# Start of the MLP stage's first matmul group relative to the end of the norm stage, with the wait lists that norm_part returns

A Trainium2 kernel in raw Bass, reviewed for correctness before it was run.

## The reference

~~~python
import math
import jax, jax.numpy as jnp
from jax import lax
import numpy as np
D_MODEL = 1024
BATCH = 1
SEQ = 1024
DEPTH = 1
DEC_BATCH = 8
DEC_SEQ = 8
PAST_LEN = 4096
PAGE_SIZE = 128
HEAD_DIM = 64
N_ATT_HEADS = 8
ATT_BRANCHES = ((128, 1), (512, 4), (2048, 16))
MAX_WINDOW = 2048
ROPE_THETA = 500000.0
ROPE_DIM = HEAD_DIM // 4
N_RET_HEADS = 4
RET_QK_DIM = 64
RET_V_DIM = 128
RET_THETA = 10000.0
RET_CHUNK = 128
ATT_WIDTH = N_ATT_HEADS * HEAD_DIM
RET_QK_WIDTH = N_RET_HEADS * RET_QK_DIM
RET_V_WIDTH = N_RET_HEADS * RET_V_DIM
MIX_WIDTH = ATT_WIDTH + RET_V_WIDTH
IN_WIDTH = 3 * ATT_WIDTH + 2 * RET_QK_WIDTH + 2 * RET_V_WIDTH
D_FF = 4 * D_MODEL
EPS = 1e-6
kernel_name = 'hybrid_dilated_attn_retention_decode_step'
F32 = jnp.float32
def _rms(x):
    x32 = x.astype(F32)
    return (x32 * lax.rsqrt(jnp.mean(x32 * x32, axis=-1, keepdims=True) + EPS)).astype(x.dtype)
def _adaln(c, w, b, n):
    mod = jnp.dot(jax.nn.silu(c), w) + b
    return jnp.split(mod[:, None, :], n, axis=-1)
def _partial_rope(x, pos):
    half = ROPE_DIM // 2
    inv = ROPE_THETA ** (-jnp.arange(0, ROPE_DIM, 2, dtype=F32) / ROPE_DIM)
    ang = pos.astype(F32)[:, None] * inv[None, :]
    cos = jnp.cos(ang)[None, :, None, :]
    sin = jnp.sin(ang)[None, :, None, :]
    x32 = x.astype(F32)
    x1 = x32[..., :half]
    x2 = x32[..., half:ROPE_DIM]
    out = jnp.concatenate([x1 * cos - x2 * sin, x2 * cos + x1 * sin, x32[..., ROPE_DIM:]], axis=-1)
    return out.astype(x.dtype)
def _ret_rotate(x, pos):
    inv = RET_THETA ** (-jnp.linspace(0.0, 1.0, RET_QK_DIM // 2, dtype=F32))
    ang = pos.astype(F32)[:, None] * inv[None, :]
    cos = jnp.cos(ang)[None, :, None, :]
    sin = jnp.sin(ang)[None, :, None, :]
    xr = x.astype(F32).reshape(x.shape[:-1] + (RET_QK_DIM // 2, 2))
    x1, x2 = xr[..., 0], xr[..., 1]
    return jnp.stack([x1 * cos - x2 * sin, x2 * cos + x1 * sin], axis=-1).reshape(x.shape)
def _project(z, w_in, pos):
    B, T, _ = z.shape
    p = jnp.dot(z, w_in)
    o1 = ATT_WIDTH
    o2 = o1 + ATT_WIDTH
    o3 = o2 + ATT_WIDTH
    o4 = o3 + RET_QK_WIDTH
    o5 = o4 + RET_QK_WIDTH
    o6 = o5 + RET_V_WIDTH
    qa, ka, va, qr, kr, vr, gr = jnp.split(p, [o1, o2, o3, o4, o5, o6], axis=-1)
    qa = _partial_rope(qa.reshape(B, T, N_ATT_HEADS, HEAD_DIM), pos)
    ka = _partial_rope(ka.reshape(B, T, N_ATT_HEADS, HEAD_DIM), pos)
    va = va.reshape(B, T, N_ATT_HEADS, HEAD_DIM)
    qr = _ret_rotate(qr.reshape(B, T, N_RET_HEADS, RET_QK_DIM), pos)
    kr = _ret_rotate(kr.reshape(B, T, N_RET_HEADS, RET_QK_DIM), pos) * (RET_QK_DIM ** -0.5)
    vr = vr.reshape(B, T, N_RET_HEADS, RET_V_DIM).astype(F32)
    return qa, ka, va, qr, kr, vr, gr
def _masked_softmax(s, valid):
    s = jnp.where(valid, s, -jnp.inf)
    m = jnp.max(s, axis=-1, keepdims=True)
    p = jnp.exp(s - m)
    l = jnp.sum(p, axis=-1, keepdims=True)
    return p / l, (m + jnp.log(l))[..., 0]
def _dilated_branch_prompt(q, k, v, window, dil):
    B, S, H, Dh = q.shape
    n = window // dil
    M = S // dil
    nb = -(-M // n)
    pad = nb * n - M
    def blocks(t):
        t = t.reshape(B, M, dil, H, Dh).transpose(0, 2, 1, 3, 4)
        t = jnp.pad(t, ((0, 0), (0, 0), (0, pad), (0, 0), (0, 0)))
        return t.reshape(B, dil, nb, n, H, Dh)
    def with_prev(t):
        prev = jnp.pad(t, ((0, 0), (0, 0), (1, 0), (0, 0), (0, 0), (0, 0)))[:, :, :nb]
        return jnp.concatenate([prev, t], axis=3)
    qb = blocks(q)
    kw = with_prev(blocks(k))
    vw = with_prev(blocks(v))
    s = jnp.einsum('brcqhd,brckhd->brchqk', qb, kw).astype(F32) * (HEAD_DIM ** -0.5)
    qi = jnp.arange(n)[:, None]
    kj = jnp.arange(2 * n)[None, :]
    dist = qi + n - kj
    kg = jnp.arange(nb)[:, None, None] * n - n + kj[None]
    valid = (dist[None] >= 0) & (dist[None] <= n) & (kg >= 0)
    p, lse = _masked_softmax(s, valid[None, None, :, None])
    o = jnp.einsum('brchqk,brckhd->brcqhd', p, vw.astype(F32))
    o = o.reshape(B, dil, nb * n, H, Dh)[:, :, :M].transpose(0, 2, 1, 3, 4).reshape(B, S, H, Dh)
    lse = lse.transpose(0, 1, 2, 4, 3).reshape(B, dil, nb * n, H)[:, :, :M]
    lse = lse.transpose(0, 2, 1, 3).reshape(B, S, H)
    return o, lse
def _dilated_branch_sample(q, k_all, v_all, L, window, dil):
    T = q.shape[1]
    n = window // dil
    idx = L + jnp.arange(T)[:, None] - dil * jnp.arange(n + 1)[None, :]
    valid = idx >= 0
    idxc = jnp.maximum(idx, 0)
    kg = k_all[:, idxc]
    vg = v_all[:, idxc]
    s = jnp.einsum('bqhd,bqkhd->bhqk', q, kg).astype(F32) * (HEAD_DIM ** -0.5)
    p, lse = _masked_softmax(s, valid[None, None])
    o = jnp.einsum('bhqk,bqkhd->bqhd', p, vg.astype(F32))
    return o, lse.transpose(0, 2, 1)
def _combine(outs, lses):
    w = jax.nn.softmax(jnp.stack(lses, axis=0), axis=0)
    return jnp.sum(w[..., None] * jnp.stack(outs, axis=0), axis=0)
def _retention(q, k, v, state0):
    B, T, H, dk = q.shape
    dv = v.shape[-1]
    chunk = math.gcd(T, RET_CHUNK)
    nc = T // chunk
    log_g = jnp.log1p(-jnp.exp2(-5.0 - jnp.arange(H, dtype=F32)))
    i = jnp.arange(chunk, dtype=F32)
    rel = i[:, None] - i[None, :]
    dmask = jnp.where(rel[None] >= 0, jnp.exp(jnp.maximum(rel, 0.0)[None] * log_g[:, None, None]), 0.0)
    qc = q.reshape(B, nc, chunk, H, dk)
    kc = k.reshape(B, nc, chunk, H, dk)
    vc = v.reshape(B, nc, chunk, H, dv)
    s = jnp.einsum('bnqhd,bnkhd->bnhqk', qc, kc) * dmask
    inner = jnp.einsum('bnhqk,bnkhe->bnqhe', s, vc)
    d_in = jnp.exp((chunk - 1.0 - i)[:, None] * log_g[None, :])
    d_out = jnp.exp((i + 1.0)[:, None] * log_g[None, :])
    kv = jnp.einsum('bnkhd,bnkhe->nbhde', kc * d_in[:, :, None], vc)
    g_chunk = jnp.exp(chunk * log_g)[None, :, None, None]
    def step(st, kv_c):
        return g_chunk * st + kv_c, st
    s_final, s_prev = lax.scan(step, state0, kv)
    cross = jnp.einsum('bnqhd,nbhde->bnqhe', qc * d_out[:, :, None], s_prev)
    return (inner + cross).reshape(B, T, H, dv), s_final
def _ret_out(o, g, gain):
    B, T = o.shape[:2]
    mu = jnp.mean(o, axis=-1, keepdims=True)
    var = jnp.mean(jnp.square(o - mu), axis=-1, keepdims=True)
    on = ((o - mu) * lax.rsqrt(var + EPS)).reshape(B, T, RET_V_WIDTH) * gain
    return jax.nn.silu(g.astype(F32)) * on
def _mlp(z, w1, w2):
    return jnp.dot(jnp.square(jax.nn.relu(jnp.dot(z, w1))), w2)
def _prompt_layer(x, c, w_ada, b_ada, w_in, ret_gain, w_out, w_ff1, w_ff2):
    B, S, _ = x.shape
    pos = jnp.arange(S, dtype=jnp.int32)
    sh_a, sc_a, g_a, sh_f, sc_f, g_f = _adaln(c, w_ada, b_ada, 6)
    z = _rms(x) * (1 + sc_a) + sh_a
    qa, ka, va, qr, kr, vr, gr = _project(z, w_in, pos)
    outs, lses = [], []
    for window, dil in ATT_BRANCHES:
        o, lse = _dilated_branch_prompt(qa, ka, va, window, dil)
        outs.append(o)
        lses.append(lse)
    att = _combine(outs, lses).reshape(B, S, ATT_WIDTH)
    state0 = jnp.zeros((B, N_RET_HEADS, RET_QK_DIM, RET_V_DIM), F32)
    ret, state = _retention(qr, kr, vr, state0)
    mix = jnp.concatenate([att, _ret_out(ret, gr, ret_gain)], axis=-1).astype(x.dtype)
    x = x + g_a * jnp.dot(mix, w_out)
    x = x + g_f * _mlp(_rms(x) * (1 + sc_f) + sh_f, w_ff1, w_ff2)
    keep = min(MAX_WINDOW, S)
    return x, ka[:, S - keep:], va[:, S - keep:], state
def _sample_layer(x, c, ck, cv, st, w_ada, b_ada, w_in, ret_gain, w_out, w_ff1, w_ff2):
    DB, T, _ = x.shape
    L = ck.shape[1]
    pos = PAST_LEN + jnp.arange(T, dtype=jnp.int32)
    sh_a, sc_a, g_a, sh_f, sc_f, g_f = _adaln(c, w_ada, b_ada, 6)
    z = _rms(x) * (1 + sc_a) + sh_a
    qa, ka, va, qr, kr, vr, gr = _project(z, w_in, pos)
    k_all = jnp.concatenate([ck.astype(ka.dtype), ka], axis=1)
    v_all = jnp.concatenate([cv.astype(va.dtype), va], axis=1)
    outs, lses = [], []
    for window, dil in ATT_BRANCHES:
        o, lse = _dilated_branch_sample(qa, k_all, v_all, L, window, dil)
        outs.append(o)
        lses.append(lse)
    att = _combine(outs, lses).reshape(DB, T, ATT_WIDTH)
    ret, state = _retention(qr, kr, vr, st.astype(F32))
    mix = jnp.concatenate([att, _ret_out(ret, gr, ret_gain)], axis=-1).astype(x.dtype)
    x = x + g_a * jnp.dot(mix, w_out)
    x = x + g_f * _mlp(_rms(x) * (1 + sc_f) + sh_f, w_ff1, w_ff2)
    return x, ka, va, state
def _final_norm(x, c, w, b):
    sh, sc = _adaln(c, w, b, 2)
    return _rms(x) * (1 + sc) + sh
def setup_inputs(seed: int = 0) -> dict:
    key = jax.random.key(seed)
    ks = jax.random.split(key, 16)
    cache_len = min(MAX_WINDOW, PAST_LEN)
    def nrm(k, shape, s):
        return jax.random.normal(k, shape, F32) * s
    return {
        'x_prompt': nrm(ks[0], (BATCH, SEQ, D_MODEL), 1.0),
        'x_sample': nrm(ks[1], (DEC_BATCH, DEC_SEQ, D_MODEL), 1.0),
        'c_prompt': nrm(ks[2], (BATCH, D_MODEL), 1.0),
        'c_sample': nrm(ks[3], (DEC_BATCH, D_MODEL), 1.0),
        'cache_k': nrm(ks[4], (DEPTH, DEC_BATCH, cache_len, N_ATT_HEADS, HEAD_DIM), 1.0),
        'cache_v': nrm(ks[5], (DEPTH, DEC_BATCH, cache_len, N_ATT_HEADS, HEAD_DIM), 1.0),
        'state_ret': nrm(ks[6], (DEPTH, DEC_BATCH, N_RET_HEADS, RET_QK_DIM, RET_V_DIM), 1.0),
        'w_ada': nrm(ks[7], (DEPTH, D_MODEL, 6 * D_MODEL), 0.5 * D_MODEL ** -0.5),
        'b_ada': nrm(ks[8], (DEPTH, 6 * D_MODEL), 0.02),
        'w_in': nrm(ks[9], (DEPTH, D_MODEL, IN_WIDTH), D_MODEL ** -0.5),
        'ret_gain': 1.0 + nrm(ks[10], (DEPTH, RET_V_WIDTH), 0.02),
        'w_out': nrm(ks[11], (DEPTH, MIX_WIDTH, D_MODEL), MIX_WIDTH ** -0.5),
        'w_ff1': nrm(ks[12], (DEPTH, D_MODEL, D_FF), D_MODEL ** -0.5),
        'w_ff2': nrm(ks[13], (DEPTH, D_FF, D_MODEL), D_FF ** -0.5),
        'w_ada_f': nrm(ks[14], (D_MODEL, 2 * D_MODEL), 0.5 * D_MODEL ** -0.5),
        'b_ada_f': nrm(ks[15], (2 * D_MODEL,), 0.02),
    }
def reference(x_prompt, x_sample, c_prompt, c_sample, cache_k, cache_v, state_ret,
              w_ada, b_ada, w_in, ret_gain, w_out, w_ff1, w_ff2, w_ada_f, b_ada_f):
    xp, xs = x_prompt, x_sample
    kp_l, vp_l, sp_l, ks_l, vs_l, ss_l = [], [], [], [], [], []
    for l in range(DEPTH):
        xp, kp, vp, sp = _prompt_layer(xp, c_prompt, w_ada[l], b_ada[l], w_in[l], ret_gain[l],
                                       w_out[l], w_ff1[l], w_ff2[l])
        xs, ksn, vsn, ssn = _sample_layer(xs, c_sample, cache_k[l], cache_v[l], state_ret[l],
                                          w_ada[l], b_ada[l], w_in[l], ret_gain[l],
                                          w_out[l], w_ff1[l], w_ff2[l])
        kp_l.append(kp)
        vp_l.append(vp)
        sp_l.append(sp)
        ks_l.append(ksn)
        vs_l.append(vsn)
        ss_l.append(ssn)
    y_prompt = _final_norm(xp, c_prompt, w_ada_f, b_ada_f)
    y_sample = _final_norm(xs, c_sample, w_ada_f, b_ada_f)
    return (y_prompt, y_sample, jnp.stack(kp_l), jnp.stack(vp_l), jnp.stack(sp_l),
            jnp.stack(ks_l), jnp.stack(vs_l), jnp.stack(ss_l))
_drawn_inputs = setup_inputs
def setup_inputs(seed=0):
    import zlib
    import numpy as np
    out = dict(_drawn_inputs(seed))
    spreads = {}
    factors = {'cache_k': 3.201, 'ret_gain': 8.0}
    for name, (base, spread) in spreads.items():
        noise = np.random.default_rng([zlib.crc32(name.encode()), seed]).standard_normal(out[name].shape)
        drawn = base * np.exp(spread * noise) if base else spread * noise
        out[name] = __import__('jax').numpy.asarray(drawn.astype(out[name].dtype))
    for name, factor in factors.items():
        out[name] = (out[name] * factor).astype(out[name].dtype)
    return out
~~~

## The kernel before

This version passed the check below.

Parts that the change does not touch are left out, as marked.

~~~python
import math
from contextlib import ExitStack
import numpy as np
import concourse.bass as bass
from concourse import mybir
F32 = mybir.dt.float32
F32R = mybir.dt.float32r
ALU = mybir.AluOpType
ACT = mybir.ActivationFunctionType
ds = bass.ds
P = 128
D = 1024
KT = D // P
S = 1024
TT = S // P
DB, DS = 8, 8
NS = DB * DS
PAST = 4096
L = 2048
H, HD = 8, 64
AW = H * HD
RH, RD, RV = 4, 64, 128
IN_W = 3 * AW + 2 * RH * RD + 2 * RH * RV
CH = 512
FF = 4 * D
MOD_W = 8 * D
SH_A, SC_A, G_A, SH_F, SC_F, G_F, SH_L, SC_L = range(8)
FIRST_MODS = 2
COLUMNS_OF = {SH_A: 0, SC_A: 1, SH_F: 2, SC_F: 3}
NC = 1 + DB
LO_ROW = 32
AW_CH = 256
EPS = 1e-6
NEG = -1e30
BRANCHES = ((128, 1), (512, 4), (2048, 16))
SCALE = HD ** -0.5
OLD = 1536
KTILES = 10
NKEYS = KTILES * P + DS
GF = 256
NG = FF // GF
# ... lines 42 to 52 left out
def constants():
# ... lines 54 to 58 left out
    t = np.tile(np.arange(DS), 2 * H)
    c["bias_s"] = log_count(L + t[:, None] - keys[None, :])
    pos_p = np.arange(S)
    pos_s = PAST + np.tile(np.arange(DS), DB)
    att = 500000.0 ** (-np.arange(0, 16, 2) / 16.0)
    ret = 10000.0 ** (-np.linspace(0.0, 1.0, RD // 2, dtype=f).astype(np.float64))
    def table(fn, powers, pos, heads):
        a = fn(angles(powers, pos).astype(np.float64)).astype(f)
        return np.tile(a, (1, heads))
    def by_tile(a):
        return np.ascontiguousarray(a.reshape(TT, P, -1).transpose(1, 0, 2).reshape(P, -1))
    c["rope_p"] = np.concatenate([np.tile(by_tile(table(g, att, pos_p, 2)), (1, 2)) for g in (np.cos, np.sin)], 1)
# ... lines 71 to 95 left out
GCHUNK_S = [float(np.float32(math.exp(DS * math.log1p(-2.0 ** (-5 - h))))) for h in range(RH)]
# ... lines 97 to 108 left out
class Stage:
    used = []
    def __init__(self, nc, name, clear=False):
        self.nc, self.name, self.ctx = nc, name, ExitStack()
        if clear:
            self.ctx.callback(self.clear)
    def sb(self, name, shape, dt=F32):
        return self.ctx.enter_context(self.nc.sbuf_tensor(f"{self.name}_{name}", shape, dt))
    def sem(self, name):
        self.used.append(self.nc.alloc_semaphore(f"{self.name}_{name}"))
# ... lines 119 to 125 left out
def stage_modulation(nc, io, ps, ident, mod_p, x, xs, ss, c_parts):
    st = Stage(nc, "mod")
    CHUNKS = FIRST_MODS * D // CH
    with st.ctx:
# ... lines 130 to 141 left out
        def _(sp):
# ... lines 143 to 148 left out
            for t in range(TT):
                sp.dma_start(x[:, t, :], io["x_prompt"][0, t * P:(t + 1) * P, :]).then_inc(x_in[t], 16)
            sp.dma_start(xs[:], io["x_sample"].rearrange("b t d -> (b t) d")).then_inc(x_in[TT], 16)
            sp.wait_ge(mod_done, CHUNKS)
            sp.dma_start(io["mod"][:, 0:FIRST_MODS * D], mrow[:]).then_inc(stored, 16)
# ... lines 154 to 175 left out
        def _(dve_):
# ... lines 177 to 204 left out
            dve_.wait_ge(mod_turned, 1)
            steps.done(dve_.tensor_copy(mod_p[:, 0:FIRST_MODS, :],
                                        ps[:, 6, 0:10 * FIRST_MODS * KT].rearrange("p (m k c) -> p m k c", k=KT, c=10)[:, :, :, 0]))
            dve_.wait_ge(x_in[TT], 16)
            dve_.wait_ge(squared, TT)
            dve_.tensor_tensor_reduce(sq[0][0:NS, :], xs[:], xs[:], 1.0, 0.0, ALU.mult, ALU.add,
                                      ss[0:NS, 0, TT:TT + 1]).then_inc(squared, 1)
def load_columns(eng, io, mod_p, vectors, sem):
    for m in vectors:
        eng.dma_start(mod_p[:, COLUMNS_OF[m], :], io["mod"][0, m * D:(m + 1) * D].rearrange("(k p) -> p k", p=P),
                      allow_slow_non_contiguous=True).then_inc(sem, 16)
def load_rows(eng, io, prompt, sample, m, sem):
    if prompt is not None:
# ... lines 218 to 233 left out
def norm_part(st, block, io, ps, ident, mod_p, z_hi, z_lo, zs, sh, sc, jsh, jsc, x, xs, ss, scs, shs, zf,
              sp_extra=None, act_extra=None, pool_extra=None):
    T = {n: st.sb(f"norm_{n}", [P, 16]) for n in ("v", "r", "t", "ss")}
    s_in, dve, v_ready, root = (st.sem(n) for n in ("s_in", "dve", "v_ready", "root"))
    r_ready, xn_dve, xn_act, xs_ready, turned, zf_ready, hi_ready, lo_dve, lo_pool = (
        st.sem(n) for n in ("r_ready", "xn_dve", "xn_act", "xs_ready", "turned", "zf_ready", "hi_ready", "lo_dve", "lo_pool"))
    zs_turned, zs_hi = st.sem("zs_turned"), st.sem("zs_hi")
    units = [(h, k) for h in range(2) for k in range(KT)]
    @block.sync
    def _(sp):
        if sp_extra:
            sp_extra(sp)
        for dst, m in ((scs, sc), (shs, sh)):
            load_rows(sp, io, None, dst, m, s_in)
    def low_part(eng, u, done):
        h, k = units[u]
        cols = slice(h * CH, (h + 1) * CH)
        eng.wait_ge(hi_ready, u + 1)
        eng.tensor_tensor(z_lo[:, k, cols], zf[u % 4], z_hi[:, k, cols].bitcast(F32), ALU.subtract).then_inc(done, 1)
    @block.scalar
    def _(act):
# ... lines 255 to 261 left out
        for u, (h, k) in enumerate(units):
            act.wait_ge(zf_ready, u + 1)
            act.copy(z_hi[:, k, h * CH:(h + 1) * CH], zf[u % 4]).then_inc(hi_ready, 1)
        act.wait_ge(zs_turned, 1)
        act.copy(zs[:, :, 0:NS], ps[:, 7, :].rearrange("p (k n) -> p k n", n=NS)).then_inc(zs_hi, 1)
    @block.gpsimd
    def _(pool):
        if pool_extra:
            pool_extra(pool)
        for u in range(1, len(units), 2):
            low_part(pool, u, lo_pool)
    @block.vector
    def _(dve_):
        steps = Steps(dve_, dve)
        steps.done(dve_.tensor_scalar(mod_p[:, jsc, :], mod_p[:, jsc, :], 1.0, None, ALU.add))
        steps.then(dve_.tensor_tensor(T["ss"][:, 0:9], ss[:, 0, 0:9], ss[:, 1, 0:9], ALU.add))
        rms_rows(steps, v_ready, root, T, 9)
# ... lines 279 to 281 left out
        def sample():
            dve_.wait_ge(s_in, 16 * 16)
            steps.then(dve_.tensor_scalar(scs, scs, 1.0, None, ALU.add))
            steps.then(dve_.scalar_tensor_tensor(out=xs[:], in0=xs[:], scalar=T["r"][0:NS, 8:9], in1=scs,
                                                 op0=ALU.mult, op1=ALU.mult))
            dve_.tensor_tensor(xs[:], xs[:], shs, ALU.add).then_inc(xs_ready, 1)
        for u, (h, k) in enumerate(units):
            dve_.wait_ge(turned, u + 1)
            if u >= 4 and u % 2:
                dve_.wait_ge(lo_pool, u // 2 - 1)
            elif u >= 4:
                dve_.wait_ge(lo_dve, u // 2 - 1)
            dve_.tensor_scalar(zf[u % 4], ps[:, u % 6, :], mod_p[:, jsc, k:k + 1], mod_p[:, jsh, k:k + 1],
                               ALU.mult, ALU.add).then_inc(zf_ready, 1)
            if u == KT:
                sample()
            if u % 2:
                low_part(dve_, u - 1, lo_dve)
        dve_.wait_ge(zs_hi, 1)
        dve_.tensor_tensor(zs[:, :, NS:P], ps[:, 7, :].rearrange("p (k n) -> p k n", n=NS),
                           zs[:, :, 0:NS].bitcast(F32), ALU.subtract).then_inc(zf_ready, 1)
    @block.tensor
    def _(pe):
        for u, (h, k) in enumerate(units):
            pe.wait_ge(xn_dve, 2 * (h + 1))
            pe.wait_ge(xn_act, 2 * (h + 1))
            if u >= 6:
                pe.wait_ge(zf_ready, u - 5)
            for j in range(4):
                mm = pe.transpose(ps[:, u % 6, j * P:(j + 1) * P], x[:, 4 * h + j, k * P:(k + 1) * P], ident[:])
            mm.then_inc(turned, 1)
        pe.wait_ge(xs_ready, 1)
        for k in range(KT):
            mm = pe.transpose(ps[:, 7, k * NS:(k + 1) * NS], xs[:, k * P:(k + 1) * P], ident[0:NS, 0:NS])
        mm.then_inc(zs_turned, 1)
    n = len(units)
    return ([(hi_ready, n), (lo_dve, n // 2), (lo_pool, n // 2), (zs_hi, 1), (zf_ready, n + 1)],
            [(turned, n // 2)], [(turned, n), (zs_turned, 1)])
def wait_all(eng, waits):
    for sem, count in waits:
        eng.wait_ge(sem, count)
def stage_projection(nc, io, ps, ident, mod_p, z_hi, z_lo, zs, x, xs_room, ss, c_parts):
    st = Stage(nc, "inp")
    w_dram, out = io["w_in"], io["proj"]
    NCH = IN_W // CH
    OUTS = TT + 1
    BANKS, ROWS = 6, 2
    QUARTERS = 4
    quarter = lambda q: slice(q * KT // QUARTERS, (q + 1) * KT // QUARTERS)
    ADA = (6 - FIRST_MODS) * D // AW_CH
    PIECES = ADA + 2 * D // AW_CH
    PER = PIECES // NCH
    assert PIECES == NCH * PER and 2 * PER == TT
    with st.ctx:
        raw = [x[:, s * TT // 2:(s + 1) * TT // 2, :].rearrange("p t (a c) -> p (t a) c", c=CH) for s in range(2)]
        w_hi = [st.sb(f"whi{s}", [P, KT, CH], F32R) for s in range(2)]
        w_lo = [st.sb(f"wlo{s}", [P, KT, CH], F32R) for s in range(2)]
        row = [st.sb(f"row{s}", [P, CH]) for s in range(ROWS)]
        room = st.sb("room", [P, 2 * KT * AW_CH])
        a_hi, a_lo = (st.sb(n, [P, KT, AW_CH], F32R) for n in ("a_hi", "a_lo"))
        a_raw = [room[:, s * KT * AW_CH:(s + 1) * KT * AW_CH].rearrange("p (k c) -> p k c", k=KT) for s in range(2)]
        a_row = [xs_room[0:NC, s * AW_CH:(s + 1) * AW_CH] for s in range(2)]
        a_low = [xs_room[0:NC, (2 + s) * AW_CH:(3 + s) * AW_CH] for s in range(2)]
        raw_in = [[st.sem(f"raw_in{s}_{q}") for q in range(QUARTERS)] for s in range(2)]
        raw_free, w_free, w_hi_done, made, bank_free, a_hi_done, a_ready, a_made, a_low_done, added, a_sum = (
            st.sem(n) for n in ("raw_free", "w_free", "w_hi_done", "made", "bank_free", "a_hi_done", "a_ready", "a_made",
                                "a_low_done", "added", "a_sum"))
        row_free = [st.sem(f"row_free{s}") for s in range(ROWS)]
        a_in, stored = ([st.sem(f"{n}{s}") for s in range(2)] for n in ("a_in", "stored"))
        wv = w_dram.rearrange("o (k p) n -> p (o k) n", p=P)
        ada = io["w_ada"].rearrange("o (k p) n -> p (o k) n", p=P)
        ada_f = io["w_ada_f"].rearrange("(k p) n -> p k n", p=P)
        xs = xs_room[0:NS, :]
        scs, shs = room[0:NS, 0:D], room[0:NS, D:2 * D]
        zf = [room[:, 2 * D + u * CH:2 * D + (u + 1) * CH] for u in range(4)]
        block = st.block()
        z_ready, half_read, x_read = norm_part(st, block, io, ps, ident, mod_p, z_hi, z_lo, zs, SH_A, SC_A, 0, 1, x, xs, ss,
                                               scs, shs, zf)
        def load_weights(eng, i, s):
            eng.wait_ge(raw_free, QUARTERS * (2 * i + s) + QUARTERS)
            for q in range(QUARTERS):
                eng.dma_start(raw[s][:, quarter(q), :],
                              wv[:, quarter(q), ds(i * 2 * CH + s * CH, CH)]).then_inc(raw_in[s][q], 16)
        @block.sync
        def _(sp):
            def load(s, w, b, col):
                sp.dma_start(a_raw[s], w[:, :, ds(col, AW_CH)]).then_inc(a_in[s], 16)
                sp.dma_start(a_row[s], b[ds(col, AW_CH)].partition_broadcast(NC)).then_inc(a_in[s], 16)
            def store(t, s, col):
                sp.wait_ge(a_sum, t + 1)
                sp.dma_start(io["mod"][:, ds(col, AW_CH)], a_row[s]).then_inc(stored[s], 16)
            first, last = FIRST_MODS * D, 6 * D
            sp.sem_inc(raw_free, 2 * QUARTERS)
            wait_all(sp, half_read)
            load_weights(sp, 0, 0)
            wait_all(sp, x_read)
            load_weights(sp, 0, 1)
            wait_all(sp, z_ready)
            load(0, ada_f, io["b_ada_f"], 0)
            load(1, ada_f, io["b_ada_f"], AW_CH)
# ... lines 382 to 432 left out
        def _(pe):
            pe.sem_inc(w_free, 2)
            wait_all(pe, z_ready)
            with pe.Fori(0, NCH // 2) as i:
                for s in range(2):
                    for o in range(OUTS):
# ... lines 439 to 441 left out
                        if o < TT:
                            parts = ((z_hi, w_hi), (z_hi, w_lo), (z_lo, w_hi))
                            cols = slice(o * P, (o + 1) * P)
                        else:
                            parts = ((zs, w_hi), (zs, w_lo))
                            cols = slice(0, P)
                        for k in range(KT):
                            if o == 0 and k % (KT // QUARTERS) == 0:
                                pe.wait_ge(raw_free, QUARTERS * (2 * i + s) + 2 * QUARTERS + k // (KT // QUARTERS) + 1)
                            for a, (z, w) in enumerate(parts):
                                mm = pe.matmul(bank, z[:, k, cols], w[s][:, k, :], start=(k == 0 and a == 0),
                                               stop=(k == KT - 1 and a == len(parts) - 1))
                        mm.then_inc(made, 1)
                        if o % 2 and o < TT:
                            j = o // 2
                            t = PER * (2 * i + s) + j
                            pe.wait_ge(a_ready, t + 1)
                            pe.wait_ge(added, t + 1)
                            for k in range(KT):
                                for a, w in enumerate((a_hi, a_lo)):
                                    mm = pe.matmul(ps[0:NS, 6 + j % 2, 0:AW_CH], c_parts[:, k, :], w[:, k, :],
                                                   start=(k == 0 and a == 0), stop=(k == KT - 1 and a == 1))
                            mm.then_inc(a_made, 1)
                    pe.wait_ge(made, i * 2 * OUTS + (s + 1) * OUTS)
                    pe.sem_inc(w_free, 1)
        @block.scalar
        def _(act):
            def high_piece(t, s, turn):
                act.wait_ge(a_in[s], 32 * turn + 32)
                act.copy(a_hi[:], a_raw[s]).then_inc(a_hi_done, 1)
            def chunk(i, s, more_weights=True, last=False):
                if more_weights:
                    load_weights(act, i + 1, s)
                for o in range(OUTS):
# ... lines 476 to 480 left out
                    act.dma_start(out[o * P:(o + 1) * P, ds(i * 2 * CH + s * CH, CH)],
                                  row[n % ROWS][:]).then_inc(row_free[n % ROWS], 16)
                    if o % 2 and o < TT:
                        j = o // 2
                        t = PER * (2 * i + s) + j
                        act.wait_ge(a_made, t + 1)
                        act.copy(a_low[j % 2], ps[LO_ROW:LO_ROW + NC, 6 + j % 2, 0:AW_CH]).then_inc(a_low_done, 1)
                        if not (last and j == PER - 1):
                            high_piece(t + 1, (j + 1) % 2, PER * i + (PER * s + j + 1) // 2)
            wait_all(act, z_ready)
            act.sem_inc(bank_free, BANKS)
            for r in range(ROWS):
                act.sem_inc(row_free[r], 16)
            high_piece(0, 0, 0)
            with act.Fori(0, NCH // 2 - 1) as i:
                for s in range(2):
                    chunk(i, s)
            chunk(NCH // 2 - 1, 0, more_weights=False)
            chunk(NCH // 2 - 1, 1, more_weights=False, last=True)
            for r in range(ROWS):
                act.wait_ge(row_free[r], 16 * (NCH * OUTS // ROWS) + 16)
def banks(ps, first, n):
    return ps[:, first:first + n, :].rearrange("p b c -> p (b c)")
def stage_prompt_attention(nc, io, ps, ident, mix_hi, mix_lo):
    st = Stage(nc, "att", clear=True)
    UNITS = 2 * TT
    HALF = HD // 8
# ... lines 508 to 741 left out
def stage_prompt_retention(nc, io, ps, ident, mix_hi, mix_lo):
    st = Stage(nc, "ret")
    W2 = 2 * RV
    with st.ctx:
# ... lines 746 to 775 left out
        QC, KC, VC, GC = 3 * AW, 3 * AW + RH * RD, 3 * AW + 2 * RH * RD, 3 * AW + 2 * RH * RD + RH * RV
        even_odd = lambda x: x.rearrange("p t (j e) -> p t j e", e=2)
        by_chunk = lambda x: x.rearrange("p (t c) -> p t c", t=TT)
        Q_BANK, K_BANK, KV_BANK = 6, 0, 4
        O_BANK = (2, KV_BANK)
        T_BANK = (Q_BANK, K_BANK)
# ... lines 782 to 992 left out
def stage_sample_heads(nc, io, ps, ident, mix_s, q_blocks, kT_new, K, k_in):
    st = Stage(nc, "smp", clear=True)
    QC, VC, GC = 3 * AW, 3 * AW + 2 * RH * RD, 3 * AW + 2 * RH * RD + RH * RV
# ... lines 996 to 1144 left out
def stage_sample_attention(nc, io, ps, ident, mix_s, q_blocks, kT_new, K, k_in):
    st = Stage(nc, "cache")
    CHUNKS = ((0, 4), (4, 4), (8, 2))
    PAIRS = DB // 2
    with st.ctx:
        bias = st.sb("bias", [P, NKEYS])
        V = [st.sb(f"V{b}", [P, KTILES, AW]) for b in range(2)]
# ... lines 1152 to 1169 left out
        def _(sp):
            def keys(i, b):
                sp.wait_ge(k_free, 2 * i + b - 1)
                load_cached(sp, io, "cache_k", K[b], k_in[b], 2 * i + b)
            def values(i, b, first=False):
                if not first:
                    sp.wait_ge(v_free, 2 * i + b - 1)
# ... lines 1177 to 1191 left out
        def _(pe):
# ... lines 1193 to 1233 left out
            def turn_rows(j):
# ... lines 1235 to 1237 left out
                mm.then_inc(rows_turned, 1)
            def pair(i, first=False):
                j = i - 1
                turn(i, 0)
# ... lines 1242 to 1272 left out
        def _(act):
# ... lines 1274 to 1280 left out
            def take_rows(j):
                act.wait_ge(rows_turned, j + 1)
                for h in range(0, H, 2):
                    dst, src = head_rows(j, h)
                    act.copy(dst, src).then_inc(out_act, 1)
            def pair(i, first=False):
                j = i - 1
                if not first:
# ... lines 1289 to 1309 left out
        def _(dve):
# ... lines 1311 to 1329 left out
            def take_rows(j):
                dve.wait_ge(out_act, 4 * j + 4)
                for h in range(1, H, 2):
                    dst, src = head_rows(j, h)
                    dve.tensor_copy(dst, src).then_inc(out_dve, 1)
            def pair(i, first=False):
                j = i - 1
                if not first:
# ... lines 1338 to 1351 left out
                if not first:
                    take_rows(j)
            pair(0, first=True)
            with dve.Fori(1, PAIRS) as i:
                pair(i)
# ... lines 1357 to 1362 left out
def stage_output(nc, io, ps, mod_p, mix_hi, mix_lo, mix_s, x, xs, ss):
    st = Stage(nc, "outp", clear=True)
    NCH, OUTS, BANKS = D // CH, TT + 1, 6
    QUARTERS = 4
    quarter = lambda q: slice(q * KT // QUARTERS, (q + 1) * KT // QUARTERS)
    with st.ctx:
# ... lines 1369 to 1382 left out
        def _(sp):
# ... lines 1384 to 1390 left out
            load_rows(sp, io, None, gate_s, G_A, gs_in)
            load_columns(sp, io, mod_p, (SH_F, SC_F), columns_in)
            for t in range(TT):
                sp.dma_start(x[:, t, :], io["x_prompt"][0, t * P:(t + 1) * P, :]).then_inc(x_in[t], 16)
            sp.dma_start(xs[:], io["x_sample"].rearrange("b t d -> (b t) d")).then_inc(x_in[TT], 16)
            weights(1)
            for t in range(TT):
                sp.wait_ge(added, OUTS + t + 1)
                sp.dma_start(io["x1"][t * P:(t + 1) * P, :], x[:, t, :]).then_inc(put, 16)
            sp.wait_ge(added, 2 * OUTS)
            sp.dma_start(io["x1"][S:S + NS, :], xs[:]).then_inc(put, 16)
            sp.wait_ge(put, 16 * (TT + 1))
            sp.wait_ge(columns_in, 32)
        @block.gpsimd
        def _(pool):
            pool.memset(ss[:], 0.0).then_inc(zeroed, 1)
            for c in range(NCH):
                for o in range(OUTS):
                    n = c * OUTS + o
                    dst = x[:, o, c * CH:(c + 1) * CH] if o < TT else xs[:, c * CH:(c + 1) * CH]
                    r = row[n % 2][:] if o < TT else row[n % 2][0:NS, :]
                    pool.wait_ge(gated, n + 1)
# ... lines 1413 to 1415 left out
        def _(act):
# ... lines 1417 to 1421 left out
            for c in range(NCH):
                for o in range(OUTS):
                    n = c * OUTS + o
                    if o == TT:
# ... lines 1426 to 1428 left out
                        act.wait_ge(sum_done, c + 1)
                    dst = x[:, o, c * CH:(c + 1) * CH] if o < TT else xs[:, c * CH:(c + 1) * CH]
                    rows = slice(0, P if o < TT else NS)
                    act.wait_ge(added, n + 1)
# ... lines 1433 to 1459 left out
        def _(pe):
            for c in range(NCH):
                for o in range(OUTS):
# ... lines 1463 to 1472 left out
                    for k in range(KT):
                        if o == 0 and k % (KT // QUARTERS) == 0:
                            pe.wait_ge(w_lo_done, QUARTERS * c + k // (KT // QUARTERS) + 1)
                        for a, (z, w) in enumerate(parts):
                            mm = pe.matmul(bank, z[:, k, cols], w[c][:, k, :], start=(k == 0 and a == 0),
                                           stop=(k == KT - 1 and a == len(parts) - 1))
                    mm.then_inc(made, 1)
def stage_mlp(nc, io, ps, ident, mod_p, z_hi, z_lo, zs, y, ys, ss, last_rows, last_ss):
    st = Stage(nc, "mlp")
    J = GF // P
    turned_s = lambda ps: ps[:, 4, GF:GF + J * P].rearrange("p (j n) -> p j n", n=P)[:, :, 0:NS]
    MAIN = 2 * J
    OUTS = 2 * (TT + 1)
    with st.ctx:
# ... lines 1487 to 1507 left out
            act.wait_ge(free, g + 1)
            act.copy(hi[:], raw[:]).then_inc(hi_done, 1)
        def split_lo(pool, lo, raw, hi, hi_done, ready, g):
            pool.wait_ge(hi_done, g + 1)
            pool.tensor_tensor(lo, raw[:], hi.bitcast(F32), ALU.subtract).then_inc(ready, 1)
        def load_w1(sp, g):
            sp.wait_ge(w1_ready, g + 1)
            sp.dma_start(w1_raw[:], w1v[:, :, ds(g * GF, GF)]).then_inc(w1_in, 16)
        def load_w2(sp, g):
            sp.wait_ge(w2_ready, g + 1)
            sp.dma_start(w2_raw[:], w2v[:, ds(g * J, J), :]).then_inc(w2_in, 16)
        def sp_first(sp):
            sp.sem_inc(w1_free, 1)
            sp.sem_inc(w2_free, 1)
            sp.sem_inc(w1_ready, 1)
            sp.sem_inc(w2_ready, 1)
            load_w1(sp, 0)
            load_w2(sp, 0)
        def pool_first(pool):
            split_lo(pool, w1_lo[:], w1_raw, w1_hi[:], w1_hi_done, w1_ready, 0)
        zf = [last_rows[2][:, 0:CH], last_rows[2][:, CH:2 * CH], pos[0][:], pos[1][:]]
        z_ready, _, x_read = norm_part(
            st, block, io, ps, ident, mod_p, z_hi, z_lo, zs, SH_F, SC_F, 2, 3, y, ys[0:NS, :], ss,
            last_rows[0][0:NS, :], last_rows[1][0:NS, :], zf,
            sp_extra=sp_first, pool_extra=pool_first,
            act_extra=lambda act: split_hi(act, w1_hi, w1_raw, w1_in, w1_free, w1_hi_done, 0))
        @block.sync
        def _(sp):
            wait_all(sp, z_ready)
            for dst, m in zip(last_rows, (G_F, SC_L, SH_L)):
                load_rows(sp, io, dst, None, m, rows_in)
            with sp.Fori(1, NG) as g:
                load_w1(sp, g)
                load_w2(sp, g)
            sp.wait_ge(w1_ready, NG + 1)
            for t in range(TT):
                if t >= 2:
                    sp.wait_ge(summed, t - 1)
                sp.dma_start(x1_room[:, t % 2, :], io["x1"][t * P:(t + 1) * P, :]).then_inc(x1_in[t % 2], 16)
        @block.gpsimd
        def _(pool):
            wait_all(pool, x_read)
            pool.memset(y[:], 0.0).then_inc(zeroed, 1)
            pool.memset(ys[:], 0.0).then_inc(zeroed, 1)
            pool.memset(hid_s[:], 0.0).then_inc(zeroed, 1)
            def square(g, s, u):
# ... lines 1554 to 1556 left out
                pool.tensor_tensor(x, x, x, ALU.mult).then_inc(sq_done, 1)
            def group(g, s, last=False):
                for u in range(MAIN):
                    square(g, s, u)
# ... lines 1561 to 1567 left out
            group(NG - 2, 0)
            group(NG - 1, 1, last=True)
            pool.wait_ge(rows_in, 16 * len(last_rows))
            for t in range(TT):
# ... lines 1572 to 1574 left out
        def _(act):
            def hidden(g, s, u):
                j, half = divmod(u, 2)
                act.wait_ge(sq_done, MAIN * g + u + 1)
                act.copy(h_hi[s][:, j, half * CH:(half + 1) * CH], pos[u % 2][:]).then_inc(h_hi_done, 1)
            def group(g, s, last=False):
                for u in range(MAIN):
                    act.wait_ge(made1, MAIN * g + u + 1)
                    act.wait_ge(h_ready, MAIN * g + u + 1)
                    act.activation(pos[u % 2][:], ps[:, u, :], ACT.Relu).then_inc(relu_done, 1)
                    if u == 0:
                        act.wait_ge(h_free, g + 1)
                    if u:
                        hidden(g, s, u - 1)
                hidden(g, s, MAIN - 1)
                act.wait_ge(s_made, g + 1)
                act.copy(lo_part[:], ps[NS:P, 4, 0:GF]).then_inc(s_lo, 1)
                if not last:
                    split_hi(act, w1_hi, w1_raw, w1_in, w1_free, w1_hi_done, g + 1)
                else:
                    act.wait_ge(w2_in, 16 * g + 16)
                    act.wait_ge(w1_free, g + 2)
                    act.copy(last_w2[0], w2_raw[:]).then_inc(w2_hi_done, 1)
                act.wait_ge(s_turned, g + 1)
                act.copy(hs[s][:, :, 0:NS], turned_s(ps)).then_inc(hs_hi, 1)
                if not last:
                    split_hi(act, w2_hi, w2_raw, w2_in, w2_free, w2_hi_done, g)
            with act.Fori(0, NG // 2 - 1) as i:
                for s in range(2):
                    group(2 * i + s, s)
            group(NG - 2, 0)
            group(NG - 1, 1, last=True)
            act.wait_ge(w2_ready, NG + 1)
            act.wait_ge(ss_zeroed, 1)
            sq = w2_raw[:, 0, :]
            for t in range(TT):
                act.wait_ge(summed, t + 1)
                if t:
                    act.wait_ge(squared, t)
                act.activation(sq, y[:, t, :], ACT.Square, accum_out=last_ss[:, t:t + 1]).then_inc(squared, 1)
        @block.vector
        def _(dve):
            dve.sem_inc(h_ready, 2)
            dve.sem_inc(added, 3)
            dve.sem_inc(hs_ready, 1)
            dve.wait_ge(zeroed, 3)
            dve.memset(last_ss[:], 1.0).then_inc(ss_zeroed, 1)
            def hidden(g, s):
                for u in range(MAIN):
# ... lines 1624 to 1637 left out
            def residual(t):
                dve.wait_ge(gated, t + 1)
                dve.wait_ge(x1_in[t % 2], 16 * (t // 2) + 16)
                dve.tensor_tensor(y[:, t, :], y[:, t, :], x1_room[:, t % 2, :], ALU.add).then_inc(summed, 1)
            def add(g, last=False):
                for o in range(OUTS):
                    t, c = divmod(o, 2)
                    cols = slice(c * CH, (c + 1) * CH)
                    dst = y[:, t, cols] if t < TT else ys[:, cols]
                    dve.wait_ge(made2, OUTS * g + o + 1)
                    dve.tensor_tensor(dst, dst, ps[:, 5 + o % 3, :], ALU.add).then_inc(added, 1)
                    if last and o >= 5 and o % 2:
                        residual(o // 2 - 2)
                dve.wait_ge(added, OUTS * g + OUTS + 3)
            hidden(0, 0)
            hidden_sample(0, 0)
            with dve.Fori(0, NG // 2 - 1) as i:
                for s in range(2):
                    g = 2 * i + s
                    hidden(g + 1, 1 - s)
                    add(g)
                    hidden_sample(g + 1, 1 - s)
            hidden(NG - 1, 1)
            add(NG - 2)
            hidden_sample(NG - 1, 1)
            add(NG - 1, last=True)
            residual(TT - 1)
        @block.tensor
        def _(pe):
            pe.sem_inc(h_free, 2)
            wait_all(pe, z_ready)
            def first(g, s):
                pe.wait_ge(w1_ready, g + 2)
                for u in range(MAIN):
                    j, half = divmod(u, 2)
                    rows = slice(half * CH, (half + 1) * CH)
                    for k in range(KT):
                        for a, (w, z) in enumerate(((w1_hi, z_hi), (w1_hi, z_lo), (w1_lo, z_hi))):
                            mm = pe.matmul(ps[:, u, :], w[:, k, j * P:(j + 1) * P], z[:, k, rows],
                                           start=(k == 0 and a == 0), stop=(k == KT - 1 and a == 2))
                    mm.then_inc(made1, 1)
                pe.wait_ge(hs_ready, g + 1)
                for k in range(KT):
                    for a, w in enumerate((w1_hi, w1_lo)):
                        mm = pe.matmul(ps[:, 4, 0:GF], zs[:, k, :], w[:, k, :], start=(k == 0 and a == 0),
                                       stop=(k == KT - 1 and a == 1))
                mm.then_inc(s_made, 1)
                pe.wait_ge(s_made, g + 1)
                pe.sem_inc(w1_free, 1)
            def turn_sample(g, s):
                pe.wait_ge(hid_done, g + 1)
                for j in range(J):
                    mm = pe.transpose(ps[:, 4, GF + j * P:GF + (j + 1) * P], hid_s[:, j * P:(j + 1) * P], ident[:])
                mm.then_inc(s_turned, 1)
            def second(g, s, last=False):
                hi, lo = last_w2 if last else (w2_hi[:], w2_lo[:])
                pe.wait_ge(w2_ready, g + 2)
                pe.wait_ge(h_ready, MAIN * g + MAIN + 2)
                for o in range(OUTS):
                    t, c = divmod(o, 2)
                    cols = slice(c * CH, (c + 1) * CH)
                    out = ps[:, 5 + o % 3, :]
                    pe.wait_ge(added, OUTS * g + o + 1)
                    if t < TT:
                        parts = [(h[s][:, j, t * P:(t + 1) * P], w[:, j, cols]) for j in range(J)
                                 for h, w in ((h_hi, hi), (h_hi, lo), (h_lo, hi))]
                    else:
                        if c == 0:
                            pe.wait_ge(hs_ready, g + 2)
                        parts = [(hs[s][:, j, :], w[:, j, cols]) for j in range(J) for w in (hi, lo)]
                    for a, (h, w) in enumerate(parts):
                        mm = pe.matmul(out, h, w, start=(a == 0), stop=(a == len(parts) - 1))
                    mm.then_inc(made2, 1)
                pe.wait_ge(made2, OUTS * g + OUTS)
                pe.sem_inc(w2_free, 1)
                pe.sem_inc(h_free, 1)
            first(0, 0)
            turn_sample(0, 0)
            with pe.Fori(0, NG // 2 - 1) as i:
                for s in range(2):
                    g = 2 * i + s
                    first(g + 1, 1 - s)
                    second(g, s)
                    turn_sample(g + 1, 1 - s)
            first(NG - 1, 1)
            second(NG - 2, 0)
            turn_sample(NG - 1, 1)
            second(NG - 1, 1, last=True)
def stage_last(nc, io, y, ys, last_rows, ss):
    st = Stage(nc, "last")
    _, sc, sh = last_rows
    with st.ctx:
        x1s, y_lo, sq = (st.sb(n, [NS, D]) for n in ("x1s", "y_lo", "sq"))
        gate_s, sc_s, sh_s = (st.sb(n, [NS, D]) for n in ("gate_s", "sc_s", "sh_s"))
        T = {n: st.sb(n, [P, 16]) for n in ("v", "r", "t")}
        T["ss"] = ss
        T_s = {n: st.sb(f"{n}_s", [P, 1]) for n in ("ss", "v", "r", "t")}
        x_in, m_in, dve_s, v_ready, root, scaled, done, put, sample_done, lo_done, summed, ss_ready, squared = (
# ... lines 1736 to 1789 left out
def program(nc, io):
    Stage.used.clear()
    with ExitStack() as ctx:
        held = lambda c, n, shape, dt=F32: c.enter_context(nc.sbuf_tensor(n, shape, dt))
        ps = ctx.enter_context(nc.psum_tensor("ps", [P, 8, CH], F32))
        ident, mod_p = held(ctx, "ident", [P, P]), held(ctx, "mod_p", [P, 4, KT])
        feature_parts = lambda c, n: (held(c, f"{n}_hi", [P, KT, S], F32R), held(c, f"{n}_lo", [P, KT, S], F32R),
                                      held(c, f"{n}_s", [P, KT, P], F32R))
        row_parts = lambda c, n: (held(c, n, [P, TT, D]), held(c, f"{n}_s", [P, D]), held(c, f"{n}_ss", [P, 2, 16]))
        with ExitStack() as c:
            x, xs, ss = row_parts(c, "x")
            c_parts = held(c, "c_parts", [P, KT, NS], F32R)
            stage_modulation(nc, io, ps, ident, mod_p, x, xs[0:NS, :], ss, c_parts)
            z_hi, z_lo, zs = feature_parts(c, "z")
            stage_projection(nc, io, ps, ident, mod_p, z_hi, z_lo, zs, x, xs, ss, c_parts)
        with ExitStack() as c:
            mix_hi, mix_lo, mix_s = feature_parts(c, "mix")
            stage_prompt_attention(nc, io, ps, ident, mix_hi, mix_lo)
            stage_prompt_retention(nc, io, ps, ident, mix_hi, mix_lo)
            with ExitStack() as cc:
                q_blocks, kT_new = held(cc, "q_blocks", [P, DB, 4, NS]), held(cc, "kT_new", [P, 4, NS])
                K = [held(cc, f"K{b}", [P, KTILES, AW]) for b in range(2)]
                k_in = [cc.enter_context(nc.semaphore(f"k_in{b}")) for b in range(2)]
                stage_sample_heads(nc, io, ps, ident, mix_s, q_blocks, kT_new, K, k_in)
                stage_sample_attention(nc, io, ps, ident, mix_s, q_blocks, kT_new, K, k_in)
            x, xs, ss = row_parts(c, "res")
            stage_output(nc, io, ps, mod_p, mix_hi, mix_lo, mix_s, x, xs[0:NS, :], ss)
            last_rows = [held(c, n, [P, D]) for n in ("gate_row", "scale_row", "shift_row")]
            last_ss = held(c, "last_ss", [P, 16])
            stage_mlp(nc, io, ps, ident, mod_p, mix_hi, mix_lo, mix_s, x, xs, ss, last_rows, last_ss)
            stage_last(nc, io, x, xs, last_rows, last_ss)
_INS = ["x_prompt", "x_sample", "c_prompt", "c_sample", "cache_k", "cache_v", "state_ret",
        "w_ada", "b_ada", "w_in", "ret_gain", "w_out", "w_ff1", "w_ff2", "w_ada_f", "b_ada_f"]
_OUTS = [("y_prompt", (1, S, D)), ("y_sample", (DB, DS, D)),
         ("k_prompt", (1, 1, S, H, HD)), ("v_prompt", (1, 1, S, H, HD)), ("ret_prompt", (1, 1, RH, RD, RV)),
         ("k_sample", (1, DB, DS, H, HD)), ("v_sample", (1, DB, DS, H, HD)), ("ret_sample", (1, DB, RH, RD, RV))]
def build(nc, shapes):
    io = {n: nc.dram_tensor(f"in_{n}", s, F32, kind="ExternalInput").ap() for n, s in shapes.items()}
    for n, s in _OUTS:
        io[n] = nc.dram_tensor(f"out_{n}", s, F32, kind="ExternalOutput").ap()
    io["mod"] = nc.dram_tensor("mod", (9, MOD_W), F32).ap()
    io["proj"] = nc.dram_tensor("proj", (S + P, IN_W), F32).ap()
    io["x1"] = nc.dram_tensor("x1", (S + NS, D), F32).ap()
    program(nc, io)
def kernel(**inputs):
# ... lines 1835 to 1837 left out
    arrays.update(constants())
    nc = bacc.Bacc("TRN2", target_bir_lowering=False, num_devices=1)
    build(nc, {n: a.shape for n, a in arrays.items()})
    r = run_bass_kernel_spmd(nc, [{f"in_{n}": a for n, a in arrays.items()}], core_ids=[0])
    return tuple(r.results[0][f"out_{n}"] for n, _ in _OUTS)
~~~

## The change

The first accumulation group of the MLP's first layer only needs the first 512 prompt tokens of the normalised activations. The change makes `norm_part` return an extra wait list for that half, so that TensorE can begin group `u == 0` while the second half is still being evacuated and split. TensorE takes the full list before `u == 1`. ScalarE takes it before its own loop, since its output tiles double as norm scratch.

~~~diff
--- before.py
+++ after.py
@@ -315,8 +315,9 @@
             mm = pe.transpose(ps[:, 7, k * NS:(k + 1) * NS], xs[:, k * P:(k + 1) * P], ident[0:NS, 0:NS])
         mm.then_inc(zs_turned, 1)
     n = len(units)
     return ([(hi_ready, n), (lo_dve, n // 2), (lo_pool, n // 2), (zs_hi, 1), (zf_ready, n + 1)],
+            [(hi_ready, n // 2), (lo_dve, n // 4), (lo_pool, n // 4), (zf_ready, n - 3)],
             [(turned, n // 2)], [(turned, n), (zs_turned, 1)])
 def wait_all(eng, waits):
     for sem, count in waits:
         eng.wait_ge(sem, count)
@@ -354,10 +355,10 @@
         xs = xs_room[0:NS, :]
         scs, shs = room[0:NS, 0:D], room[0:NS, D:2 * D]
         zf = [room[:, 2 * D + u * CH:2 * D + (u + 1) * CH] for u in range(4)]
         block = st.block()
-        z_ready, half_read, x_read = norm_part(st, block, io, ps, ident, mod_p, z_hi, z_lo, zs, SH_A, SC_A, 0, 1, x, xs, ss,
-                                               scs, shs, zf)
+        z_ready, _, half_read, x_read = norm_part(st, block, io, ps, ident, mod_p, z_hi, z_lo, zs, SH_A, SC_A, 0, 1, x, xs, ss,
+                                                  scs, shs, zf)
         def load_weights(eng, i, s):
             eng.wait_ge(raw_free, QUARTERS * (2 * i + s) + QUARTERS)
             for q in range(QUARTERS):
                 eng.dma_start(raw[s][:, quarter(q), :],
@@ -1525,9 +1526,9 @@
             load_w2(sp, 0)
         def pool_first(pool):
             split_lo(pool, w1_lo[:], w1_raw, w1_hi[:], w1_hi_done, w1_ready, 0)
         zf = [last_rows[2][:, 0:CH], last_rows[2][:, CH:2 * CH], pos[0][:], pos[1][:]]
-        z_ready, _, x_read = norm_part(
+        z_ready, z_half, _, x_read = norm_part(
             st, block, io, ps, ident, mod_p, z_hi, z_lo, zs, SH_F, SC_F, 2, 3, y, ys[0:NS, :], ss,
             last_rows[0][0:NS, :], last_rows[1][0:NS, :], zf,
             sp_extra=sp_first, pool_extra=pool_first,
             act_extra=lambda act: split_hi(act, w1_hi, w1_raw, w1_in, w1_free, w1_hi_done, 0))
@@ -1598,8 +1599,9 @@
                 act.wait_ge(s_turned, g + 1)
                 act.copy(hs[s][:, :, 0:NS], turned_s(ps)).then_inc(hs_hi, 1)
                 if not last:
                     split_hi(act, w2_hi, w2_raw, w2_in, w2_free, w2_hi_done, g)
+            wait_all(act, z_ready)
             with act.Fori(0, NG // 2 - 1) as i:
                 for s in range(2):
                     group(2 * i + s, s)
             group(NG - 2, 0)
@@ -1664,12 +1666,14 @@
             residual(TT - 1)
         @block.tensor
         def _(pe):
             pe.sem_inc(h_free, 2)
-            wait_all(pe, z_ready)
-            def first(g, s):
+            wait_all(pe, z_half)
+            def first(g, s, opening=False):
                 pe.wait_ge(w1_ready, g + 2)
                 for u in range(MAIN):
+                    if opening and u == 1:
+                        wait_all(pe, z_ready)
                     j, half = divmod(u, 2)
                     rows = slice(half * CH, (half + 1) * CH)
                     for k in range(KT):
                         for a, (w, z) in enumerate(((w1_hi, z_hi), (w1_hi, z_lo), (w1_lo, z_hi))):
@@ -1710,9 +1714,9 @@
                     mm.then_inc(made2, 1)
                 pe.wait_ge(made2, OUTS * g + OUTS)
                 pe.sem_inc(w2_free, 1)
                 pe.sem_inc(h_free, 1)
-            first(0, 0)
+            first(0, 0, opening=True)
             turn_sample(0, 0)
             with pe.Fori(0, NG // 2 - 1) as i:
                 for s in range(2):
                     g = 2 * i + s
~~~

## The check

The check is the build for the chip, then a run in the instruction-level simulator with its race detector on. The run must end, and the outputs must be finite and agree with the reference within bounds. The ways it can end:

A. it passes
B. a data race: two accesses to the same memory (SBUF, PSUM or DRAM) that nothing orders, a PSUM bank conflict among them
C. a semaphore race: a wait that different increments can meet, or an increment or clear that is not ordered with a wait and can change what the wait sees
D. deadlock or hang: instructions wait on each other for ever, whether the build finds the cycle, the simulator stops, or the run times out
E. NaN or inf turns up in an output or on the way
F. wrong values: finite, but they differ from the reference by more than the check allows
G. a read of memory that was never written or still holds another tile's data, or an access out of bounds
H. the build refuses the kernel: no space, an operand or instruction that the hardware rules do not allow, or a check of the builder such as low-precision accumulation
I. the chip stops the program with an error

## The review, before the run

**Return arity and order.** `norm_part` now returns four lists: full, half, half-read and x-read. The projection unpacks `z_ready, _, half_read, x_read` and the MLP unpacks `z_ready, z_half, _, x_read`. Both match the return, and these are the only two callers shown. Safe.

**Operands of the early group.** `units` is ordered with `h` outer, so units 0..7 are columns 0:512 for k = 0..7.
- `hi_ready >= 8` covers `z_hi[:, 0..7, 0:512]`, because ScalarE increments once per unit in order.
- `low_part(dve_, u - 1, lo_dve)` runs at odd u, so `lo_dve >= 4` means units 0, 2, 4 and 6.
- GpSimd takes odd units, so `lo_pool >= 4` means units 1, 3, 5 and 7.

Group `u = 0` has `j, half = 0, 0` and reads `rows` 0:512 only. ScalarE, VectorE and GpSimd are then writing columns 512:1024, which are disjoint bytes. Safe.

**PSUM bank 0.** The early group writes `ps[:, 0, :]`. The norm uses `ps[:, u % 6, :]`, so bank 0 serves units 0, 6 and 12. The last reader is VectorE's `tensor_scalar` of unit 12, whose increment takes `zf_ready` to 13. The half list waits for `n - 3 = 13`, which is exactly enough. What remains unread is banks 1, 2 and 3 (units 13, 14, 15) and bank 7 (the sample rows, read by ScalarE and VectorE). None of these is bank 0. The Trainium skill's PSUM page puts collisions and the `first_mm` clear at bank × quadrant, so working in different banks is clean.

**TensorE order.** All sixteen units' transposes and the sample transposes precede the new wait in TensorE's own stream. The weaker wait therefore cannot hold back anything the norm needs, and no cycle arises. Bank 0 has no later transpose.

**Rest of the first group.** `if opening and u == 1: wait_all(pe, z_ready)` comes before banks 1 to 3, before `ps[:, 4, 0:GF]` and before the read of `zs`. At that point `zf_ready >= 17`, so every norm bank has been read. The later calls use `opening=False` and follow in program order.

**Ordering formerly carried by `made1`.** This deserves the least trust. Before, `made1 >= 1` implied the whole norm was over; now it does not. The norm's `zf[2]` and `zf[3]` are `pos[0][:]` and `pos[1][:]`, and ScalarE's first `activation(pos[u % 2][:], ps[:, u, :], ACT.Relu)` overwrites them. VectorE may still be subtracting unit 14 from `zf[2]`, and GpSimd unit 15 from `zf[3]`. The added `wait_all(act, z_ready)` requires `lo_dve >= 8` and `lo_pool >= 8` before that write, so both reads are done. GpSimd's `square` works on `pos` after the relu, and VectorE's `hidden` should follow the ScalarE copy, so both inherit the order. `zf[0]` and `zf[1]` live in `last_rows[2]`, which SyncE reloads only after its own unchanged full wait.

**Does ScalarE's new wait deadlock?** It needs its own `hi_ready` 16 and `zs_hi` 1, which are issued earlier in its stream. It also needs `lo_dve` 8, `lo_pool` 8 and `zf_ready` 17. VectorE and GpSimd reach those from norm code that depends on TensorE transposes already issued, on ScalarE work already made and on SyncE's row loads (`s_in`), none of which waits for ScalarE's loop. No cycle.

**Weights.** `pe.wait_ge(w1_ready, g + 2)` is kept. `pool_first` runs before the low parts, and the two increments come from SyncE and the GpSimd split. The third follows TensorE's `w1_free`, so the wait cannot be met by the wrong increment.

**Residual buffers.** GpSimd's zeroing of `y`, `ys` and `hid_s` waits on `x_read`, which is unchanged. The early matmul touches none of them.

**Semaphores, numerics and space.** No semaphore or tile is added and no increment moves. The new thresholds (8, 4, 4, 13) fall on single-engine, in-order counters already waited on at intermediate values. Operands, flags and accumulation order are identical.

The remaining doubt is an omitted MLP allocation that might overlay norm scratch. The visible `zf`, scale and shift aliases are all accounted for.

A 93%, B 4%, C 1%, D 1%, E 0%, F 0.5%, G 0.3%, H 0.2%, I 0%.

Forecast: A

## The result

The version passed the check.

## An earlier try

An earlier version of this change failed with a data race:

~~~text
RaceCondition: Single-core race (core 0)
WRITE(mlp_pos0) without proper synchronization with prior op READ(mlp_pos0) which is DVE instruction #940, but this WRITE is only synchronized with DVE instructions through #939.
Prior Instruction I-6298 : DVE TensorTensor wait:S[mlp_hi_ready]>=15 out=[dt.float32r@mix_lo_set+6656:[[8192, 128], [1, 512]]] in=[dt.float32@mlp_pos0_set:[[512, 128], [1, 512]], dt.float32@mix_hi_set+6656:[[8192, 128], [1, 512]]] op=AluOpType.subtract  update:S[mlp_lo_dve]++1
Current Instruction I-6586 : ACT Activation wait:S[mlp_h_ready]>=R[Activation_tmp_6582] out=[dt.float32@mlp_pos0_set:[[512, 128], [1, 512]]] in=[dt.float32@ps_set:[[4096, 128], [1, 512]], 0, 1, 0] func=ActivationFunctionType.Relu  update:S[mlp_relu_done]++1
~~~

From that version to this one:

~~~diff
--- before.py
+++ after.py
@@ -1594,18 +1594,19 @@
                     split_hi(act, w1_hi, w1_raw, w1_in, w1_free, w1_hi_done, g + 1)
                 else:
                     act.wait_ge(w2_in, 16 * g + 16)
                     act.wait_ge(w1_free, g + 2)
                     act.copy(last_w2[0], w2_raw[:]).then_inc(w2_hi_done, 1)
                 act.wait_ge(s_turned, g + 1)
                 act.copy(hs[s][:, :, 0:NS], turned_s(ps)).then_inc(hs_hi, 1)
                 if not last:
                     split_hi(act, w2_hi, w2_raw, w2_in, w2_free, w2_hi_done, g)
+            wait_all(act, z_ready)
             with act.Fori(0, NG // 2 - 1) as i:
                 for s in range(2):
                     group(2 * i + s, s)
             group(NG - 2, 0)
             group(NG - 1, 1, last=True)
             act.wait_ge(w2_ready, NG + 1)
             act.wait_ge(ss_zeroed, 1)
             sq = w2_raw[:, 0, :]
             for t in range(TT):
~~~

## Which parts matter

Each of these was run through the same check:

- the change without its part at lines 319 to 319 (from `[(turned, n // 2)], [(turned, n), (zs_turned, 1)])`) of the kernel before: was refused by the build ("ValueError: not enough values to unpack (expected 4, got 3) /   line 1843, in kernel: build(nc, {n: a.shape for n, a in arrays.items()}) /   line 1836, in build: program(nc, io)")
- the change without its part at lines 1602 to 1602 (from `with act.Fori(0, NG // 2 - 1) as i:`) of the kernel before: failed with a data race ("RaceCondition: Single-core race (core 0) / WRITE(mlp_pos0) without proper synchronization with prior op READ(mlp_pos0) which is DVE instruction #940, but this WRITE is only synchronized with DVE instructions through #939. / Prior Instruction I-6298 : DVE TensorTensor wait:S[mlp_hi_ready]>=15 out=[dt.float32r@mix_lo_set+6656:[[8192, 128], [1, 512]]] in=[dt.float32@mlp_pos0_set:[[512, 128], [1, 512]], dt.float32@mix_hi_set+6656:[[8192, 128], [1, 512]]] op=AluOpType.subtract  update:S[mlp_lo_dve]++1")

## Why

**The first ScalarE write to `pos[0]`.** This is the riskiest place, and two runs decide it.

- In the MLP call, `zf` ends in `pos[0][:], pos[1][:]`, so norm units 2, 6, 10 and 14 use `pos[0]` as scratch.
- Before the change, `act.wait_ge(made1, MAIN * g + u + 1)` implied that TensorE had already taken the whole `z_ready` list.
- After it, the first count of `made1` implies, of the two norm lists, only `z_half`, whose `lo_dve` term is `n // 4` = 4. That covers VectorE's subtractions for units 0, 2, 4 and 6. Unit 14's subtraction is the eighth.
- `wait_all(act, z_ready)` restores the order with `lo_dve` at 8, before ScalarE's loop.

The earlier try, and the run without that line, both stop with the same race. The prior read waits `S[mlp_hi_ready]>=15`, and `low_part` waits for `u + 1`, so it is unit 14. Its output offset 6656 is 6 × 1024 + 512, that is k = 6 in the second half. The later write is the `ACT.Relu` into `pos0` from the start of `ps`, that is `u == 0`.

**Why ScalarE's other waits did not cover it.** ScalarE's own norm copies need `zf_ready` up to 16, which proves unit 15's `tensor_scalar`. In VectorE's code, `low_part(dve_, u - 1, lo_dve)` for unit 14 comes directly after that. This is consistent with "only synchronized with DVE instructions through #939", though the report does not name #939.

The activation also waits on `h_ready`, and its first count comes from the priming `dve.sem_inc(h_ready, 2)`. The Trainium skill's page "PSUM — Partial Sum Buffer" says that an increment on a sequencer-only instruction does not signal that earlier engine work is complete. The report prints that wait and still finds the race.

**`pos[1]`.** The `u == 1` activation needs a second count of `made1`. TensorE's `u == 1` group follows `if opening and u == 1:` with the full wait, which holds `lo_pool` at 8. GpSimd's read of unit 15 is therefore ordered through `made1` as well.

**Bank 0.** Units 0, 6 and 12 use it. `(zf_ready, n - 3)` is 13, the count that unit 12's read completes. Without this term TensorE would know only `zf_ready` 10, from `pe.wait_ge(zf_ready, u - 5)` at unit 15. A smaller threshold would let the matmul overwrite a bank that VectorE may still read (not run).

**Banks 1 to 3, bank 4 and `zs`.** Units 13, 14 and 15 occupy banks 1, 2 and 3. Group `u == 1` also reads columns 512:1024. The full wait before it covers both, and the later read of `zs`. Dropping that wait would expose bank 1 and the second half of `z_hi` and `z_lo` (not run).

**First-half operands.** `hi_ready` 8, `lo_dve` 4 and `lo_pool` 4 are exactly units 0 to 7, which `units` lists before the second half. The concurrent norm writes to `z_hi` and `z_lo` go to other columns.

**No hang.** ScalarE's new wait stands after all its norm copies, the one that raises `zs_hi` included. The increments it needs stand in the norm code of ScalarE, VectorE and GpSimd, ahead of any work that depends on this loop.

**Return arity.** Leaving the new list out was refused with "expected 4, got 3". That shows both ends must change together. It says nothing about the thresholds in the list.

**Not settled.** No run varied the thresholds or removed the `u == 1` wait, so their necessity rests on the counts above. No timing is shown.

## On a chip

A simulator pass does not show that the early start runs right or saves time on a chip; no chip run or timing is shown. The new overlap puts a matmul write in bank 0 beside VectorE reads of banks 1 to 3 and ScalarE and VectorE reads of bank 7; that accesses to different banks run clean on trn2 is stated as measured on the Trainium skill's page "PSUM — Partial Sum Buffer".

## The review in hindsight

The forecast was right. The deciding step was the paragraph "Ordering formerly carried by `made1`": it noticed that a wait elsewhere had been relying on TensorE's full list, followed the `zf` alias to `pos`, and named ScalarE's first activation and unit 14's read of `zf[2]`. Those are the very two accesses in the race report of the earlier try and of the run without the ScalarE wait. Working out `n - 3` = 13 from units 0, 6 and 12 closed bank 0 in the same way.

One step is looser than the code. The review says ScalarE's first activation "overwrites them" and treats the new ScalarE wait as what protects both `pos` tiles. Only `pos[0]` depends on it. `pos[1]` is written at `u == 1`, after a second count of `made1`, and TensorE takes the full list before that group. The review quoted `pos[u % 2]` and the `u == 1` wait but did not join them.

It also left out the activation's wait on `h_ready`, which is primed by `dve.sem_inc(h_ready, 2)` and might be mistaken for protection. Neither point changes the verdict.

## What to carry to other kernels

When an engine's wait is weakened so that it can start early, list every engine that waits on a semaphore which that engine raises: some may have been ordered only through the stronger wait. Follow scratch aliases across stages, because here the race was on a reused tile and not on the data whose wait was relaxed. Count the last reader of each buffer, and give an engine that lost its implied order an explicit wait on a semaphore that the reading instruction itself raises. A priming increment placed after that instruction in program order, with no wait for that instruction and no drain in between, is no completion signal.
